# A change to a kernel

A Trainium2 kernel in raw Bass. Each change is traced through the code before it is run; then its result is given, and at the end why.

## The inputs

From the reference program:

~~~python
D_MODEL = 1024
BATCH = 1
SEQ = 512
DEPTH = 1
HEAD_DIM = 64
NSA_HEADS = 8
NSA_KV_HEADS = 2
NSA_REP = NSA_HEADS // NSA_KV_HEADS
CMP_LEN = 32
CMP_STRIDE = 16
CMP_HID = 256
SEL_LEN = 64
SEL_TOPN = 16
WINDOW = 512
SEL_FORCE = 1e4
MLA_HEADS = 8
Q_LORA = 256
KV_LORA = 128
QK_NOPE = 64
QK_ROPE = 32
V_DIM = 64
ROPE_THETA = 10000.0
N_BUCKETS = 32
MAX_DISTANCE = 2048
PEER_HEADS = 8
PEER_NKEYS = 128
PEER_EXPERTS = PEER_NKEYS * PEER_NKEYS
PEER_QDIM = 256
PEER_TOPK = 16
PEER_CHUNK = 128
Q_BLOCK = 128
EPS = 1e-6
NEG = -1e30
NSA_WIDTH = NSA_HEADS * HEAD_DIM
MLA_WIDTH = MLA_HEADS * V_DIM
KV_WIDTH = NSA_KV_HEADS * HEAD_DIM
IN_SIZES = (NSA_WIDTH,) + (KV_WIDTH,) * 6 + (3 * NSA_HEADS, Q_LORA, KV_LORA, QK_ROPE)
IN_TOTAL = NSA_WIDTH + 6 * KV_WIDTH + 3 * NSA_HEADS + Q_LORA + KV_LORA + QK_ROPE
kernel_name = "hymba_nsa_mla_peer_block"
_drawn_inputs = setup_inputs
def setup_inputs(seed: int = 0) -> dict:
    key = jax.random.key(seed)
    k = jax.random.split(key, 26)
    L = DEPTH
    def nrm(kk, shape, scale):
        return jax.random.normal(kk, shape, jnp.float32) * scale
    def gain(kk, shape):
        return 1.0 + 0.05 * jax.random.normal(kk, shape, jnp.float32)
    positions = (jnp.arange(SEQ, dtype=jnp.int32)[None, :]
                 + jax.random.randint(k[1], (BATCH, 1), 0, 4096, dtype=jnp.int32))
    return {
        "x": nrm(k[0], (BATCH, SEQ, D_MODEL), 1.0),
        "positions": positions,
        "norm1_g": gain(k[2], (L, D_MODEL)),
        "w_in": nrm(k[3], (L, D_MODEL, IN_TOTAL), D_MODEL ** -0.5),
        "cmp_pos": nrm(k[4], (L, CMP_LEN, HEAD_DIM), 0.1),
        "cmp_k_w1": nrm(k[5], (L, CMP_LEN * HEAD_DIM, CMP_HID), (CMP_LEN * HEAD_DIM) ** -0.5),
        "cmp_k_w2": nrm(k[6], (L, CMP_HID, HEAD_DIM), CMP_HID ** -0.5),
        "cmp_v_w1": nrm(k[7], (L, CMP_LEN * HEAD_DIM, CMP_HID), (CMP_LEN * HEAD_DIM) ** -0.5),
        "cmp_v_w2": nrm(k[8], (L, CMP_HID, HEAD_DIM), CMP_HID ** -0.5),
        "t5_bias": nrm(k[9], (N_BUCKETS, NSA_HEADS), 0.5),
        "q_norm_g": gain(k[10], (L, Q_LORA)),
        "w_q_up": nrm(k[11], (L, Q_LORA, MLA_HEADS * (QK_NOPE + QK_ROPE)), Q_LORA ** -0.5),
        "kv_norm_g": gain(k[12], (L, KV_LORA)),
        "w_kv_up": nrm(k[13], (L, KV_LORA, MLA_HEADS * (QK_NOPE + V_DIM)), KV_LORA ** -0.5),
        "grp_norm_nsa": gain(k[14], (L, NSA_WIDTH)),
        "grp_norm_mla": gain(k[15], (L, MLA_WIDTH)),
        "w_out": nrm(k[16], (L, NSA_WIDTH + MLA_WIDTH, D_MODEL), (NSA_WIDTH + MLA_WIDTH) ** -0.5),
        "norm2_g": gain(k[17], (L, D_MODEL)),
        "peer_wq": nrm(k[18], (L, D_MODEL, PEER_HEADS * PEER_QDIM), D_MODEL ** -0.5),
        "peer_keys1": nrm(k[19], (L, PEER_NKEYS, PEER_QDIM // 2), (PEER_QDIM // 2) ** -0.5),
        "peer_keys2": nrm(k[20], (L, PEER_NKEYS, PEER_QDIM // 2), (PEER_QDIM // 2) ** -0.5),
        "peer_u": nrm(k[21], (L, PEER_EXPERTS, D_MODEL), D_MODEL ** -0.5),
        "peer_v": nrm(k[22], (L, PEER_EXPERTS, D_MODEL), PEER_HEADS ** -0.5),
        "final_g": gain(k[23], (D_MODEL,)),
    }
def setup_inputs(seed=0):
    import zlib
    import numpy as np
    out = dict(_drawn_inputs(seed))
    spreads = {}
    factors = {}
    for name, (base, spread) in spreads.items():
        noise = np.random.default_rng([zlib.crc32(name.encode()), seed]).standard_normal(out[name].shape)
        drawn = base * np.exp(spread * noise) if base else spread * noise
        out[name] = jnp.asarray(drawn.astype(out[name].dtype))
    for name, factor in factors.items():
        out[name] = (out[name] * factor).astype(out[name].dtype)
    return out
~~~

## The kernel

This version passes the check below. Parts that the changes do not touch are left out, as marked.

~~~python
from contextlib import ExitStack
import numpy as np
import concourse.bass as bass
from concourse import mybir
F32 = mybir.dt.float32
F32R = mybir.dt.float32r
BF16 = mybir.dt.bfloat16
I32 = mybir.dt.int32
U32 = mybir.dt.uint32
ALU = mybir.AluOpType
ACT = mybir.ActivationFunctionType
X = mybir.AxisListType.X
P = 128
D = 1024
S = 512
# ... lines 16 to 18 left out
HEADS = 8
GROUPS = 2
NSA_W = HEADS * DH
CMP_LEN, CMP_STRIDE, CMP_HID = 32, 16, 256
# ... lines 23 to 26 left out
HALF = ROPE // 2
# ... lines 28 to 39 left out
NKEYS = 128
TOPK = 16
PH = 8
GT = QT - 1
DT = GT * P
SLOTS = PH * TOPK
# ... lines 46 to 52 left out
class Region:
    def __init__(self, nc, start, end):
        self.nc, self.at, self.end = nc, start, end
    def take(self, name, shape, dt=F32):
        size = int(np.prod(shape[1:])) * (2 if dt == BF16 else 4)
        tensor = self.nc.alloc_sbuf_tensor_at(name, shape, dt, offset=self.at)
        self.at += (size + 31) // 32 * 32
        assert self.at <= self.end, (name, self.at, self.end)
        return tensor
# ... lines 62 to 69 left out
def project(nc, io, m, psum):
    with ExitStack() as ctx:
        sb = m.scratch().take
        m.spent = []
        def sem(name):
            m.spent.append(ctx.enter_context(nc.semaphore(name)))
            return m.spent[-1]
        early = m.early()
        h_hi = early.take("hn_hi", [P, KD, S], F32R)
        h_lo = early.take("hn_lo", [P, KD, S], F32R)
        early = m.early()
        part = early.take("part", [P, 4, QT, HEADS, HALF])
# ... lines 82 to 129 left out
        step, red_ok, trig_ok, gate_e = sem("rope_step"), sem("red_ok"), sem("trig_ok"), sem("gate_e")
# ... lines 131 to 159 left out
        def _(pool):
# ... lines 161 to 167 left out
            pool.affine_select(out=m.mask[:, S - P:S], in_=m.mask[:, S - P:S], compare_op=ALU.is_ge, fill=NEG,
                               base=0, pattern=[[-1, P]], channel_multiplier=1)
            pool.affine_select(out=m.seen[:, :], in_=m.seen[:, :], compare_op=ALU.is_ge, fill=0.0,
                               base=-(CMP_LEN - 1), pattern=[[0, 1]], channel_multiplier=1).then_inc(ones_ok, 1)
# ... lines 172 to 277 left out
        def _(dve):
            chain = [0]
            def link(ins):
                chain[0] += 1
                ins.then_inc(step, 1)
                dve.wait_ge(step, chain[0])
# ... lines 284 to 362 left out
            def blocks():
                dve.wait_ge(pair_ok, 128)
                for c in range(2):
                    for g in range(GROUPS):
                        raw = pairs[:, c, g, :]
                        raw = bass.AP(tensor=raw.tensor, offset=raw.offset,
# ... lines 369 to 537 left out
def attend(nc, io, m, psum):
# ... lines 539 to 547 left out
    with ExitStack() as ctx:
        sb = m.scratch().take
        def sem(name):
            return ctx.enter_context(nc.semaphore(name))
# ... lines 552 to 555 left out
        top = sb("top", [P, n_units, 4])
# ... lines 557 to 706 left out
        def _(dve):
            chain = [0]
            def link(ins):
                chain[0] += 1
                ins.then_inc(c_step, 1)
                dve.wait_ge(c_step, chain[0])
            def factor(u):
                i, b, h = units[u]
                dve.wait_ge(e_ok, u + 1)
                gate = m.gate[:, i, :].rearrange("p (h b) -> p b h", b=3)
# ... lines 717 to 772 left out
def output(nc, io, m, psum):
    with ExitStack() as ctx:
        sb = m.scratch().take
        def sem(name):
            return ctx.enter_context(nc.semaphore(name))
# ... lines 778 to 871 left out
        def _(pe):
# ... lines 873 to 900 left out
            for t in range(QT):
                pe.wait_ge(y_dg, t + 1)
                for k in range(KD):
                    mm = pe.matmul(psum[:, k, t * P:(t + 1) * P], m.x[:, t, k * P:(k + 1) * P], scale[:, t, :],
                                   start=True, stop=True)
                    if t == QT - 1:
# ... lines 907 to 912 stand in the diff
class Chain:
    def __init__(self, dve, step, pause):
        self.dve, self.step, self.pause, self.n = dve, step, pause, 0
    def link(self, ins, before_max=False):
        self.n += 1
        ins.then_inc(self.step, 1)
# ... lines 919 to 950 stand in the diff
            return ctx.enter_context(nc.semaphore(name))
        raw, keys = m.wq_raw, m.keys
# ... lines 953 to 962 left out
        def _(pool):
            pool.tensor_tensor(m.h_raw[:, :, :], m.h_hi[:, :, 0:DT].bitcast(F32), m.h_lo[:, :, 0:DT].bitcast(F32),
                               ALU.add).then_inc(m.hraw_ok, 1)
# ... lines 966 to 992 left out
        def _(dve):
            def split(h, c):
                dve.wait_ge(hi_ok, 2 * h + 1 + c)
                dve.tensor_tensor(lo[:, c].rearrange("p k n -> p (k n)"), raw[:, c].rearrange("p k n -> p (k n)"),
                                  hi[:, c].rearrange("p k n -> p (k n)").bitcast(F32), ALU.subtract).then_inc(lo_ok, 1)
            def scores(h, c):
                dve.wait_ge(s_mm, 2 * h + 1 + c)
                for t in range(QT):
                    ins = dve.tensor_copy(peer_score(m, t, h, c), psum[:, 2 + c, t * P:(t + 1) * P])
                ins.then_inc(s_ok, 1)
            chain = Chain(dve, r_step, m.pause)
            split(0, 0)
            split(0, 1)
            for h in range(rounds):
                if h + 1 < rounds:
                    for c in range(2):
                        split(h + 1, c)
# ... lines 1010 to 1017 stand in the diff
                for c in range(2):
                    pe.wait_ge(lo_ok, 2 * h + 1 + c)
                    if not first:
# ... lines 1021 to 1034 left out
N_TILES = NKEYS
ROUNDS = N_TILES // 2
QUAD = 4
CHUNK = P
CHUNKS = DT // CHUNK
QUADS = CHUNK // QUAD
U_BUFS = 4
# ... lines 1042 to 1068 stand in the diff
    for (a, x), (b, y) in zip(points, points[1:]):
# ... lines 1070 to 1075 stand in the diff
    return sum(u_buf(j) == u_buf(i) for j in range(i + 1))
def u_before(i):
    return max((j for j in range(i) if u_buf(j) == u_buf(i)), default=None)
def experts(nc, io, m, psum):
    with ExitStack() as ctx:
        sb = m.scratch().take
        def sem(name):
            return ctx.enter_context(nc.semaphore(name))
# ... lines 1084 to 1088 left out
        lo_ok = sem("ulo_ok")
        a_out, w_out = m.a_out, m.w_out
        r_step, routed_ok, g_exp, g_norm, slot_mm, slots_ok = (
            sem("r_step"), sem("routed_ok"), sem("g_exp"), sem("g_norm"), sem("slot_mm"), sem("slots_ok"))
        hot_ok, is1_ok, w_mm, w_ok = sem("hot_ok"), sem("is1_ok"), sem("w_mm"), sem("w_ok")
        iota_ok = sem("iota_ok")
        eid_ok, dot_ok, sact_ok, coef_ok = sem("eid_ok"), sem("dot_ok"), sem("sact_ok"), sem("coef_ok")
        ug_in = [sem(f"ug_in{k}") for k in range(U_RING)]
        block = ctx.enter_context(nc.Block())
        own = slice(SLOTS, 2 * SLOTS)
        def raw(i):
# ... lines 1100 to 1102 left out
        def _(sp):
            def load(i):
                j = u_before(i)
                if j is not None and j < WHOLE:
                    sp.wait_ge(a_mm, j + 1)
                elif j is not None:
                    sp.wait_ge(lo_ok, j - WHOLE + 1)
                sp.dma_start(raw(i), io.uT[i]).then_inc(raw_in[u_buf(i)], 16)
            def store(i):
                sp.wait_ge(a_ok, i + 1)
                sp.dma_start(io.acts[i], act_out[:, i % 2, :]).then_inc(a_out[i % 2], 16)
            load(2)
            for i in range(N_TILES):
                if i + 3 < N_TILES:
                    load(i + 3)
                if i == N_TILES - 2:
                    for c in range(2):
                        sp.wait_ge(lo_ok, N_TILES - 6 + c - WHOLE + 1)
                        sp.dma_start(m.v_first[:, c, :, DT:S],
                                     io.v[c * P:(c + 1) * P, :].rearrange("p (k n) -> p k n", k=KD)
# ... lines 1123 to 1135 stand in the diff
            pool.wait_ge(eid_ok, 1)
            for s in range(SLOTS):
                k = s % U_RING
                if s >= U_RING:
                    pool.wait_ge(dot_ok, s - U_RING + 1)
# ... lines 1141 to 1144 left out
        def _(act):
            def split(i):
                act.wait_ge(raw_in[u_buf(i)], 16 * u_loads(i))
                act.activation(hi[:, i % 2], raw(i), ACT.Copy).then_inc(hi_ok, 1)
            def gelu(i):
# ... lines 1150 to 1152 left out
                act.activation(act_out[:, c, :], psum[:, c, 0:DT], ACT.Gelu).then_inc(a_ok, 1)
            def soften(n, first, count):
                act.wait_ge(routed_ok, n)
                cols = slice(first * SLOTS, (first + count) * SLOTS)
                act.activation(m.routed[:, 2, cols], m.routed[:, 2, cols], ACT.Exp).then_inc(g_exp, 1)
# ... lines 1158 to 1166 stand in the diff
                    split(i + 1)
# ... lines 1168 to 1190 stand in the diff
            link = chain.link
# ... lines 1192 to 1208 stand in the diff
                g3 = m.routed[:, 2, part * SLOTS:(part + 1) * SLOTS].rearrange("p (u k) -> p u k", k=TOPK)
                link(dve.tensor_reduce(m.gsum[:, 0, :], g3, X, ALU.add))
# ... lines 1211 to 1221 stand in the diff
                def twice(x):
                    return x.unsqueeze(2).to_broadcast([P, CHUNK, 2])
                for c in range(2):
                    dve.tensor_copy(m.slot_key[:, c], twice(psum[:, 4, c * P:(c + 1) * P]))
                src = psum[:, 4, 2 * P:3 * P]
                link(dve.tensor_copy(m.slot_gate[:, 0], twice(src)))
                for n in range(1, 3):
                    link(dve.tensor_tensor(m.slot_rest[:, :], src, m.slot_gate[:, n - 1, :, 0], ALU.subtract))
                    ins = dve.tensor_copy(m.slot_gate[:, n], twice(m.slot_rest[:, :]))
                    if n == 1:
                        link(ins)
                    src = m.slot_rest[:, :]
                ins.then_inc(slots_ok, 1)
                dve.wait_ge(slots_ok, ch + 1)
            def dot(s):
                k = s % U_RING
                dve.wait_ge(ug_in[k], 16 * (s // U_RING) + 16)
                dve.tensor_tensor_reduce(m.u_rows[:, k, :], m.u_rows[:, k, :], m.h_tok[:, :], 1.0, 0.0,
                                         ALU.mult, ALU.add, m.sdot[:, s:s + 1]).then_inc(dot_ok, 1)
            def rest(i):
                dve.wait_ge(hi_ok, i - WHOLE + 1)
                dve.tensor_tensor(lo[:, i % 2], raw(i), hi[:, i % 2].bitcast(F32), ALU.subtract).then_inc(lo_ok, 1)
            def hots(q):
                cols = slice(q % QUADS * QUAD, (q % QUADS + 1) * QUAD)
                if q >= 2:
                    dve.wait_ge(w_mm, q - 1)
                def each(x):
                    return x[:, cols, :].unsqueeze(2).to_broadcast([P, QUAD, NKEYS // 2, 2])
                def pairs(x):
                    return x.rearrange("p t (a b) -> p t a b", b=2)
                iota = m.iota_pairs[:, :, :].unsqueeze(1).to_broadcast([P, QUAD, NKEYS // 2, 2])
                dve.tensor_tensor(pairs(m.is1[:, q % 2]), iota, each(m.slot_key[:, 0]), ALU.is_equal
                                  ).then_inc(is1_ok, 1)
                dve.tensor_tensor(pairs(m.hot2[:, q % 2]), iota, each(m.slot_key[:, 1]), ALU.is_equal)
                dve.wait_ge(is1_ok, q + 1)
                for g in range(3):
                    ins = dve.tensor_tensor(pairs(m.hot1[:, q % 2, g]), pairs(m.is1[:, q % 2]), each(m.slot_gate[:, g]),
# ... lines 1259 to 1299 stand in the diff
        @block.tensor
        def _(pe):
            def tile(i):
                c = i % 2
                if i < WHOLE:
                    pe.wait_ge(raw_in[u_buf(i)], 16 * u_loads(i))
                else:
                    pe.wait_ge(lo_ok, i - WHOLE + 1)
                if i >= 2:
                    pe.wait_ge(a_ok, i - 1)
                if i < WHOLE:
                    for k in range(KD):
                        mm = pe.matmul(psum[:, c, 0:DT], raw(i)[:, k, :], m.h_raw[:, k, :], start=(k == 0), stop=(k == KD - 1))
                else:
                    mm = product3(pe, psum[:, c, 0:DT], hi[:, c], lo[:, c], m.h_hi[:, :, 0:DT], m.h_lo[:, :, 0:DT])
                mm.then_inc(a_mm, 1)
            def turn(ch):
                pe.wait_ge(g_norm, ch + 1)
                if ch:
                    pe.wait_ge(slots_ok, ch)
# ... lines 1320 to 1322 left out
            def gates(q):
                if q >= 2:
                    pe.wait_ge(w_ok, q - 1)
# ... lines 1326 to 1328 left out
                        mm = pe.matmul(psum[:, 2 + q % 2, j * P:(j + 1) * P], m.hot2[:, q % 2, j, :],
                                       m.hot1[:, q % 2, g, j, :], start=(g == 0), stop=(g == 2))
# ... lines 1331 to 1341 stand in the diff
        def sem(name):
# ... lines 1343 to 1349 stand in the diff
        stat = sb("fstat", [P, 4, QT])
# ... lines 1351 to 1362 stand in the diff
        vg_in = [sem(f"vg_in{k}") for k in range(V_RING)]
# ... lines 1364 to 1395 stand in the diff
            sp.wait_ge(f_out, 16 * QT)
        @block.gpsimd
        def _(pool):
# ... lines 1399 to 1405 left out
            for c in range(2):
                pool.wait_ge(vlo_ok[c], 1)
                pool.wait_ge(m.a_out[c], 16 * ROUNDS)
# ... lines 1409 to 1411 left out
        def _(act):
            def split(r, c, first=False):
# ... lines 1414 to 1417 left out
                else:
                    act.wait_ge(o_mm, 2 * r - 1 + c)
                    act.activation(hi[:, c, :], raw[:, c, :], ACT.Copy).then_inc(vhi_ok, 1)
                act.wait_ge(wa_ok, 2 * r + 1 + c)
                act.activation(wa_hi[:, c, :], wa[:, c, :], ACT.Copy).then_inc(wahi_ok, 1)
# ... lines 1423 to 1427 left out
            for i, t in enumerate(order):
# ... lines 1429 to 1431 left out
                else:
                    act.wait_ge(vlo_ok[0], ROUNDS)
                act.activation(junk, x2[:, t, :], ACT.Square, accum_out=stat[:, 0, t:t + 1]).then_inc(f_sq, 1)
                act.wait_ge(f_var, i + 1)
                act.activation(stat[:, 2, t:t + 1], stat[:, 1, t:t + 1], ACT.Sqrt).then_inc(f_std, 1)
        @block.vector
# ... lines 1438 to 1451 stand in the diff
                                  hi[:, c, :].bitcast(F32).rearrange("p (k n) -> p k n", k=KD), ALU.subtract
                                  ).then_inc(vlo_ok[c], 1)
# ... lines 1454 to 1456 left out
            def accumulate(s):
# ... lines 1458 to 1463 left out
                return dve.scalar_tensor_tensor(out=x2[:, GT, :], in0=v_rows[k][:, :], scalar=m.coef[:, s:s + 1],
                                                in1=x2[:, GT, :], op0=ALU.mult, op1=ALU.add)
            for j in range(N_TILES):
                weigh(j)
# ... lines 1468 to 1474 stand in the diff
                dve.tensor_tensor(xt, psum[:, 2 * t:2 * t + 2, :], xt, ALU.add).then_inc(f_add, 1)
            for i, t in enumerate(order):
# ... lines 1477 to 1484 left out
                dve.scalar_tensor_tensor(out=x2[:, t, :], in0=x2[:, t, :], scalar=stat[:, 3, t:t + 1], in1=fg[:, :],
                                         op0=ALU.mult, op1=ALU.mult).then_inc(f_ok, 1)
        @block.tensor
        def _(pe):
            def tile(r, c, first=False, last=False):
                pe.wait_ge(vlo_ok[c], r + 1)
                pe.wait_ge(walo_ok, 2 * r + 1 + c)
                for t in range(GT):
                    ts = slice(t * P, (t + 1) * P)
                    for b in range(2):
                        bs = slice(b * S, (b + 1) * S)
                        for n, (w, v) in enumerate(((wa_hi, hi), (wa_hi, lo), (wa_lo, hi))):
                            mm = pe.matmul(psum[:, 2 * t + b, :], w[:, c, ts], v[:, c, bs],
                                           start=(first and n == 0), stop=(last and n == 2), skip_group_check=True)
                    if last:
                        mm.then_inc(t_mm, 1)
                if not last:
                    mm.then_inc(o_mm, 1)
# ... lines 1503 to 1509 left out
def hymba_peer_layer(nc, io):
    KB = 1024
    m = Memory()
    base = (nc.sbuf_base + 63) // 64 * 64
    end = nc.sbuf_usable_end
    shared = base + 1 * KB + 64
    late = shared + 32 * KB
    rows = late + 16 * KB
# ... lines 1518 to 1524 stand in the diff
    m.x = Region(nc, rows, rest).take("x_rows", [P, QT, D])
    kept = Region(nc, rest, end)
# ... lines 1527 to 1534 left out
    m.gate = kept.take("gate", [P, QT, 3 * HEADS])
# ... lines 1536 to 1552 left out
    with ExitStack() as own:
# ... lines 1554 to 1561 left out
        m.scratch = lambda: Region(nc, kept.at, end)
        early = m.early()
# ... lines 1564 to 1566 left out
        m.scratch = lambda: Region(nc, attend_free, tail)
# ... lines 1568 to 1573 left out
        dense_at = late
        after = late + 2 * NKEYS * CHUNK * 4
        first = Region(nc, after, tail)
        m.h_tok = first.take("h_tok", [P, D])
        work = first.at
        m.wq_raw = first.take("wq_raw", [P, 2, KD, P])
        m.keys = first.take("keysT", [P, 2, NKEYS])
# ... lines 1581 to 1607 stand in the diff
        u_at = end // 32 * 32 - 8 * KB
        act_bytes, h_bytes = 2 * DT * 4, KD * DT * 4
        m.u_raw = Region(nc, u_at, end).take("u_raw", [P, 2, KD, P])
        m.hraw_ok = own.enter_context(nc.semaphore("hraw_ok"))
# ... lines 1612 to 1614 left out
        slots = Region(nc, work, u_at)
        m.eid = slots.take("eid", [P, SLOTS], U32)
        m.sdot = slots.take("sdot", [P, SLOTS])
        m.sact = m.sdot
# ... lines 1619 to 1622 left out
        m.iota_pairs = slots.take("iota_pairs", [P, NKEYS // 2, 2], BF16)
        m.is1 = slots.take("is1", [P, 2, QUAD, NKEYS], BF16)
        m.hot2 = slots.take("hot2", [P, 2, QUAD, NKEYS], BF16)
# ... lines 1626 to 1635 stand in the diff
        experts(nc, io, m, psum)
        m.scratch = lambda: Region(nc, kept_to, end)
# ... lines 1638 to 1646 left out
def layout(inputs):
# ... lines 1648 to 1658 left out
    q, kc, vc, ks, vs, kw, vw, gates, cq, ckv, kr = cuts
# ... lines 1660 to 1678 left out
        "w_out": tiles(a["w_out"][0]),
# ... lines 1680 to 1688 left out
class Dram:
    def __init__(self, nc, arrays):
# ... lines 1691 to 1693 left out
        def scratch(name, shape):
            return nc.dram_tensor(name, shape, F32, kind="Internal").ap()
# ... lines 1696 to 1710 left out
        self.w_out = given("w_out")
# ... lines 1712 to 1718 left out
        self.final_g = given("final_g")
        self.bias_rows = scratch("bias_rows", (HEADS, BIAS_L))
# ... lines 1721 to 1727 stand in the diff
    from concourse.bass_utils import run_bass_kernel_spmd
    arrays = layout(inputs)
# ... lines 1730 to 1733 left out
~~~

## The check

Each version is built for the chip and then run in the instruction-level simulator with its race detector on. The run must end, and the outputs must be finite and agree with the reference within bounds. A version can fail by a data race, a semaphore race, a deadlock, NaN or inf, wrong values, a read of memory that it has not written, or a refusal by the build. The simulator fills memory that was never written with NaN and refuses most reads of bytes that still belong to an earlier tile.

## Change 1, to the kernel above

~~~diff
--- before.py
+++ after.py
@@ -907,6 +907,10 @@
                         mm.then_inc(yT_mm, 1)
 LOW = -3.0e38
 ROUTE_STEPS = 4
+PAIRS = PH // 2
+LATE_PAIRS = 1
+WIDE_TO = TOPK + 7 * 8
+CANDS = WIDE_TO + 8
 def peer_score(m, t, h, c):
     part, at = {GT: (m.ps_early, 0), 0: (m.ps_early, 1), 1: (m.ps_late, 0), 2: (m.ps_late, 1)}[t]
     return part[:, (at * PH + h) * 2 + c, :]
@@ -919,32 +923,47 @@
         self.dve.wait_ge(self.step, self.n)
         if before_max:
             self.dve.memset(self.pause[:, :], 0.0)
-def route(dve, chain, m, t, h, step):
+def route(dve, chain, m, t, pair, step):
     link = chain.link
-    sides = (peer_score(m, t, h, 0), peer_score(m, t, h, 1))
+    heads = (2 * pair, 2 * pair + 1)
+    sides = [(n, h, c, 2 * n + c, peer_score(m, t, h, c)) for n, h in enumerate(heads) for c in range(2)]
     if step == 0:
-        dve.max(m.best[:, 0, 0:8], sides[0])
-        link(dve.max(m.best[:, 1, 0:8], sides[1]), True)
-        for c, x in enumerate(sides):
-            dve.max_index(m.where[:, c, h, 0:8], m.best[:, c, 0:8], x)
-            ins = dve.match_replace(m.cur2[:, c, :], m.best[:, c, 0:8], x, LOW)
+        for n, h, c, k, x in sides:
+            ins = dve.max(m.best[:, c, n, 0:8], x)
+        link(ins, True)
+        for n, h, c, k, x in sides:
+            dve.max_index(m.where[:, c, h, 0:8], m.best[:, c, n, 0:8], x)
+            ins = dve.match_replace(m.cur2[:, k, :], m.best[:, c, n, 0:8], x, LOW)
         link(ins, True)
     elif step == 1:
-        dve.max(m.best[:, 0, 8:16], m.cur2[:, 0, :])
-        link(dve.max(m.best[:, 1, 8:16], m.cur2[:, 1, :]), True)
-        for c in range(2):
-            ins = dve.max_index(m.where[:, c, h, 8:16], m.best[:, c, 8:16], m.cur2[:, c, :])
+        for n, h, c, k, x in sides:
+            ins = dve.max(m.best[:, c, n, 8:16], m.cur2[:, k, :])
+        link(ins, True)
+        for n, h, c, k, x in sides:
+            ins = dve.max_index(m.where[:, c, h, 8:16], m.best[:, c, n, 8:16], m.cur2[:, k, :])
         link(ins)
     elif step == 2:
-        link(dve.tensor_tensor(m.cand[:, :].rearrange("p (a b) -> p a b", a=TOPK),
-                               m.best[:, 0, :].unsqueeze(2).to_broadcast([P, TOPK, TOPK]),
-                               m.best[:, 1, :].unsqueeze(1).to_broadcast([P, TOPK, TOPK]), ALU.add), True)
-        link(dve.max(m.ctop[:, h, 0:8], m.cand[:, :]), True)
-        dve.max_index(m.cpos[:, h, 0:8], m.ctop[:, h, 0:8], m.cand[:, :])
-        link(dve.match_replace(m.cand2[:, :], m.ctop[:, h, 0:8], m.cand[:, :], LOW), True)
+        one, two = m.best[:, 0], m.best[:, 1]
+        dve.tensor_tensor(m.cand[:, :, 0:TOPK], one[:, :, 0:1].to_broadcast([P, 2, TOPK]), two, ALU.add)
+        dve.tensor_tensor(m.cand[:, :, TOPK:WIDE_TO].rearrange("p n (a b) -> p n a b", b=8),
+                          one[:, :, 1:8].unsqueeze(3).to_broadcast([P, 2, 7, 8]),
+                          two[:, :, 0:8].unsqueeze(2).to_broadcast([P, 2, 7, 8]), ALU.add)
+        link(dve.tensor_tensor(m.cand[:, :, WIDE_TO:CANDS], one[:, :, 8:TOPK],
+                               two[:, :, 0:1].to_broadcast([P, 2, 8]), ALU.add), True)
+        for n, h in enumerate(heads):
+            ins = dve.max(m.ctop[:, h, 0:8], m.cand[:, n, :])
+        link(ins, True)
+        for n, h in enumerate(heads):
+            dve.max_index(m.cpos[:, h, 0:8], m.ctop[:, h, 0:8], m.cand[:, n, :])
+            ins = dve.match_replace(m.cand2[:, n, :], m.ctop[:, h, 0:8], m.cand[:, n, :], LOW)
+        link(ins, True)
     else:
-        link(dve.max(m.ctop[:, h, 8:16], m.cand2[:, :]), True)
-        link(dve.max_index(m.cpos[:, h, 8:16], m.ctop[:, h, 8:16], m.cand2[:, :]), True)
+        for n, h in enumerate(heads):
+            ins = dve.max(m.ctop[:, h, 8:16], m.cand2[:, n, :])
+        link(ins, True)
+        for n, h in enumerate(heads):
+            ins = dve.max_index(m.cpos[:, h, 8:16], m.ctop[:, h, 8:16], m.cand2[:, n, :])
+        link(ins, True)
 def peer_scores(nc, io, m, psum):
     with ExitStack() as ctx:
         def sem(name):
@@ -1010,8 +1029,9 @@
                 for c in range(2):
                     scores(h, c)
                 dve.wait_ge(s_ok, 2 * h + 2)
-                for step in range(ROUTE_STEPS):
-                    route(dve, chain, m, GT, h, step)
+                if h % 2 and h // 2 < PAIRS - LATE_PAIRS:
+                    for step in range(ROUTE_STEPS):
+                        route(dve, chain, m, GT, h // 2, step)
         @block.tensor
         def _(pe):
             def turn(h, first):
@@ -1042,27 +1062,27 @@
 U_RING = 7
 V_RING = 5
 ORDER = (0, 2, 1)
-WHOLE = 64
-TURN_AT = (18, 68, 111)
-STRETCH = 40
-RESTS = (5, 10)
-TAIL_QUADS = 2
+WHOLE = 60
+PART = 32
+PARTS = CHUNK // PART
+PART_QUADS = PART // QUAD
+FIRST_QUAD = 17
+DENSER = 108
+SPARSER = 56
 EARLY_DOTS = 6
-DOTS_AT = ((TURN_AT[0], EARLY_DOTS), (TURN_AT[0] + STRETCH, 78), (TURN_AT[1], 80), (TURN_AT[1] + STRETCH - 2, SLOTS))
-STEPS_AT = (((TURN_AT[0], 0), (TURN_AT[0] + STRETCH - 4, PH * 4)),
-            ((TURN_AT[0] + STRETCH, 0), (TURN_AT[1] + 6, PH * 4)))
+DOTS_BY = 76
+def quad_tile(q):
+    if q < SPARSER:
+        return FIRST_QUAD + q * (DENSER - FIRST_QUAD) // SPARSER
+    return DENSER + (q - SPARSER) // 2
+TURN_AT = tuple(quad_tile(ch * QUADS) - 1 for ch in range(CHUNKS))
+DOTS_AT = ((TURN_AT[0], EARLY_DOTS), (WHOLE, DOTS_BY), (DENSER, SLOTS))
+STEPS_AT = (((TURN_AT[0], 0), (TURN_AT[1] - 4, PAIRS * ROUTE_STEPS)),
+            ((TURN_AT[1], 0), (TURN_AT[2] - 4, PAIRS * ROUTE_STEPS)))
 def chunk_at(ch):
     return (1, 0, 1)[ch]
 def quads_of(i):
-    for ch in range(2):
-        k = i - TURN_AT[ch]
-        if 1 <= k <= STRETCH:
-            g, k = divmod(k - 1, 10)
-            if k + 1 in RESTS:
-                return []
-            return [ch * QUADS + g * 8 + [j for j in range(10) if j + 1 not in RESTS].index(k)]
-    k = i - TURN_AT[2] - 1
-    return [2 * QUADS + k * TAIL_QUADS + b for b in range(TAIL_QUADS)] if k >= 0 else []
+    return [q for q in range(CHUNKS * QUADS) if quad_tile(q) == i]
 def due(points, i):
     if i <= points[0][0]:
         return points[0][1]
@@ -1070,6 +1090,8 @@
         if i <= b:
             return x + -(-(y - x) * (i - a) // (b - a))
     return points[-1][1]
+def gates_of(io, first, count):
+    return io.gates.rearrange("q b a t -> b q a t")[:, :, first:first + count, :]
 def u_buf(i):
     return i % U_BUFS if i < N_TILES - 4 else i % 2
 def u_loads(i):
@@ -1123,13 +1145,14 @@
                                      ).then_inc(m.v_in[c], 16)
                         sp.wait_ge(a_out[c], 16)
                         sp.wait_ge(dot_ok, SLOTS)
-                        sp.dma_start(m.acts_in[:, c, :], io.acts[c]).then_inc(m.ag_in[c], 16)
-                        sp.wait_ge(w_out, 32)
-                        sp.dma_start(m.gates_in[:, c, :], io.gates[c]).then_inc(m.ag_in[c], 16)
+                        sp.dma_start(m.acts_in[:, c, :], io.acts[c]).then_inc(m.a_in[c], 16)
+                    for part in range(PARTS):
+                        sp.wait_ge(w_out[part], 16)
+                    sp.dma_start(m.gates_in[:, :, :, :], gates_of(io, 0, 2)).then_inc(m.g_in[0], 16)
                 store(i)
         @block.gpsimd
         def _(pool):
-            pool.iota(m.iota[:, :], pattern=[[1, TOPK]], base=0, channel_multiplier=0,
+            pool.iota(m.iota[:, :, :], pattern=[[1, TOPK], [0, TOPK]], base=0, channel_multiplier=0,
                       allow_small_or_imprecise_dtypes=True).then_inc(iota_ok, 1)
             pool.iota(m.iota_pairs[:, :, :], pattern=[[2, NKEYS // 2], [1, 2]], base=0, channel_multiplier=0,
                       allow_small_or_imprecise_dtypes=True).then_inc(iota_ok, 1)
@@ -1158,9 +1181,13 @@
             def evict(q):
                 ch, n = divmod(q, QUADS)
                 act.wait_ge(w_mm, q + 1)
-                act.activation(m.dense[:, chunk_at(ORDER[ch]), :, n * QUAD:(n + 1) * QUAD].rearrange("p a t -> p t a"),
+                part, j = divmod(n, PART_QUADS)
+                if ch == 1 and j == 0:
+                    act.wait_ge(w_out[part], 16)
+                if ch == 2 and n == 2 * PART_QUADS:
+                    act.wait_ge(dot_ok, SLOTS)
+                act.activation(m.dense[:, chunk_at(ORDER[ch]), part, :, j * QUAD:(j + 1) * QUAD].rearrange("p a t -> p t a"),
                                psum[:, 2 + q % 2, :].rearrange("p (t a) -> p t a", t=QUAD), ACT.Copy).then_inc(w_ok, 1)
-            half = NKEYS // 2
             for i in range(N_TILES):
                 act.wait_ge(a_mm, i + 1)
                 if i == WHOLE - 1:
@@ -1168,23 +1195,18 @@
                 if WHOLE - 1 <= i < N_TILES - 2:
                     split(i + 2)
                 gelu(i)
-                if i == TURN_AT[0] - 1:
+                if i == TURN_AT[0] - 3:
                     soften(2, 0, 2)
-                if i in (TURN_AT[1] - 1, TURN_AT[2] - 1):
-                    soften(2 + TURN_AT.index(i + 1), 1, 1)
-                if i == TURN_AT[1]:
-                    act.wait_ge(w_out, 32)
-                if i == TURN_AT[2]:
-                    act.wait_ge(dot_ok, SLOTS)
-                    act.wait_ge(slots_ok, CHUNKS)
-                    act.activation(m.sact[:, :], m.sdot[:, :], ACT.Gelu).then_inc(sact_ok, 1)
+                if i + 3 in TURN_AT[1:]:
+                    soften(2 + TURN_AT.index(i + 3), 1, 1)
                 for q in quads_of(i):
                     evict(q)
-                    if q == QUADS - 1:
-                        act.wait_ge(w_ok, QUADS)
-                        for b in range(2):
-                            act.dma_start(io.gates[b * half:(b + 1) * half, :, :].rearrange("a b t -> b a t"),
-                                          m.dense[:, chunk_at(0), b * half:(b + 1) * half, :]).then_inc(w_out, 16)
+                    if q < QUADS and (q + 1) % PART_QUADS == 0:
+                        part = q // PART_QUADS
+                        act.wait_ge(w_ok, q + 1)
+                        act.dma_start(io.gates[part], m.dense[:, chunk_at(ORDER[0]), part]).then_inc(w_out[part], 16)
+            act.wait_ge(dot_ok, SLOTS)
+            act.activation(m.sact[:, :], m.sdot[:, :], ACT.Gelu).then_inc(sact_ok, 1)
         @block.vector
         def _(dve):
             chain = Chain(dve, r_step, m.pause)
@@ -1192,17 +1214,34 @@
             def pick(part):
                 cpos = m.cpos[:, :, :].rearrange("p h k -> p (h k)")
                 cols = slice(part * SLOTS, (part + 1) * SLOTS)
-                dve.tensor_scalar(m.rc[:, 0, :], cpos, 4, None, ALU.logical_shift_right)
-                dve.tensor_copy(m.wheref[:, :, :, :], m.where[:, :, :, :])
-                link(dve.tensor_scalar(m.rc[:, 1, :], cpos, 15, None, ALU.bitwise_and))
+                row, col = m.rcf[:, 0, :], m.rcf[:, 1, :]
+                over, first, far, near = (m.decode[:, n, :] for n in range(4))
+                dve.tensor_scalar(m.rc[:, 0, :], cpos, 3, None, ALU.logical_shift_right)
+                dve.tensor_copy(m.wheref[:, :, :, :], m.where[:, :, :, :].rearrange("p c h k -> p c (h k)").unsqueeze(3
+                                ).to_broadcast([P, 2, SLOTS, 2]))
+                link(dve.tensor_scalar(m.rc[:, 1, :], cpos, 7, None, ALU.bitwise_and))
                 link(dve.tensor_copy(m.rcf[:, :, :], m.rc[:, :, :]))
+                dve.tensor_scalar(first, row, 1.0, 8.0, ALU.is_equal, ALU.mult)
+                dve.tensor_scalar(far, row, -1.0, 0.0, ALU.add, ALU.max)
+                link(dve.scalar_tensor_tensor(out=near, in0=row, scalar=8.0, in1=col, op0=ALU.mult, op1=ALU.add))
+                link(dve.tensor_scalar(over, near, -float(WIDE_TO), 0.0, ALU.add, ALU.max))
+                dve.tensor_tensor(m.rcb[:, 0, :], far, over, ALU.add)
+                link(dve.tensor_tensor(near, col, over, ALU.subtract))
+                link(dve.tensor_tensor(m.rcb[:, 1, :], near, first, ALU.add))
+                whole = m.pick[:, :, :, :].rearrange("p h a k -> p h (a k)")
+                paired = m.pick[:, :, :, :].rearrange("p h a (k two) -> p (h a) k two", two=2)
                 for c in range(2):
-                    link(dve.tensor_tensor(m.pick[:, :, :], m.rcf[:, c, :].unsqueeze(2).to_broadcast([P, SLOTS, TOPK]),
-                                           m.iota[:, :].unsqueeze(1).to_broadcast([P, SLOTS, TOPK]), ALU.is_equal))
-                    p4 = m.pick[:, :, :].rearrange("p (h k) a -> p h k a", h=PH)
-                    link(dve.tensor_tensor(p4, p4, m.wheref[:, c].unsqueeze(2).to_broadcast([P, PH, TOPK, TOPK]),
-                                           ALU.mult))
-                    link(dve.tensor_reduce(m.routed[:, c, cols], m.pick[:, :, :], X, ALU.add))
+                    link(dve.tensor_tensor(m.pick[:, :, :, :],
+                                           m.rcb[:, c, :].rearrange("p (h k) -> p h k", h=PH).unsqueeze(2
+                                           ).to_broadcast([P, PH, TOPK, TOPK]),
+                                           m.iota[:, :, :].unsqueeze(1).to_broadcast([P, PH, TOPK, TOPK]), ALU.is_equal))
+                    link(dve.tensor_tensor(paired, paired,
+                                           m.wheref[:, c].unsqueeze(2).to_broadcast([P, SLOTS, TOPK // 2, 2]), ALU.mult))
+                    for n in (8, 4, 2):
+                        link(dve.tensor_tensor(whole[:, :, 0:n * TOPK], whole[:, :, 0:n * TOPK],
+                                               whole[:, :, n * TOPK:2 * n * TOPK], ALU.add))
+                    link(dve.tensor_tensor(m.routed[:, c, cols].rearrange("p (h k) -> p h k", h=PH),
+                                           whole[:, :, 0:TOPK], whole[:, :, TOPK:2 * TOPK], ALU.add))
                 dve.tensor_tensor(m.routed[:, 2, cols].rearrange("p (h k) -> p h k", h=PH), m.ctop[:, :, :],
                                   m.ctop[:, :, 0:1].to_broadcast([P, PH, TOPK]), ALU.subtract).then_inc(routed_ok, 1)
             def normalise(part, out):
@@ -1211,11 +1250,12 @@
                 link(dve.reciprocal(m.gsum[:, 1, :], m.gsum[:, 0, :]))
                 return dve.tensor_tensor(out.rearrange("p (u k) -> p u k", k=TOPK), g3,
                                          m.gsum[:, 1, :].unsqueeze(2).to_broadcast([P, PH, TOPK]), ALU.mult)
-            def slots(ch):
+            def gate_rows(ch):
                 dve.wait_ge(g_exp, ch + 1)
                 normalise(1, m.routed[:, 2, own]).then_inc(g_norm, 1)
                 if ch == 0:
                     link(normalise(0, m.sgate[:, :]))
+            def slots(ch):
                 dve.wait_ge(slot_mm, ch + 1)
                 if ch:
                     dve.wait_ge(hot_ok, ch * QUADS)
@@ -1259,41 +1299,38 @@
                                             ALU.mult)
                 ins.then_inc(hot_ok, 1)
             dve.wait_ge(iota_ok, 2)
+            for pair in range(PAIRS - LATE_PAIRS, PAIRS):
+                for step in range(ROUTE_STEPS):
+                    route(dve, chain, m, GT, pair, step)
             pick(0)
             link(dve.scalar_tensor_tensor(out=m.eid[:, :], in0=m.routed[:, 0, 0:SLOTS], scalar=float(NKEYS),
                                           in1=m.routed[:, 1, 0:SLOTS], op0=ALU.mult, op1=ALU.add))
             dve.tensor_copy(m.pause[:, :], m.ctop[:, 0, 0:1]).then_inc(eid_ok, 1)
-            for h in range(PH):
+            for pair in range(PAIRS):
                 for step in range(ROUTE_STEPS):
-                    route(dve, chain, m, ORDER[0], h, step)
+                    route(dve, chain, m, ORDER[0], pair, step)
             pick(1)
             dve.wait_ge(m.htok_ok, 1)
             s, step = 0, [0, 0]
-            for i in range(TURN_AT[0], N_TILES):
-                if i == TURN_AT[0]:
-                    while s < EARLY_DOTS:
-                        dot(s)
-                        s += 1
-                if i <= TURN_AT[2]:
-                    for q in quads_of(i):
-                        hots(q)
+            for i in range(TURN_AT[0] - 1, N_TILES):
                 if i >= WHOLE:
                     rest(i)
-                if i > TURN_AT[2]:
-                    for q in quads_of(i):
-                        hots(q)
+                for q in quads_of(i):
+                    hots(q)
+                if i in TURN_AT:
+                    slots(TURN_AT.index(i))
                 for ch in range(2):
                     while step[ch] < due(STEPS_AT[ch], i):
                         route(dve, chain, m, ORDER[ch + 1], step[ch] // ROUTE_STEPS, step[ch] % ROUTE_STEPS)
                         step[ch] += 1
-                        if step[ch] == PH * ROUTE_STEPS:
+                        if step[ch] == PAIRS * ROUTE_STEPS:
                             pick(1)
-                while s < due(DOTS_AT, i):
+                while i >= TURN_AT[0] and s < due(DOTS_AT, i):
                     dot(s)
                     s += 1
-                if i in TURN_AT:
-                    slots(TURN_AT.index(i))
-            assert s == SLOTS and step == [PH * ROUTE_STEPS] * 2
+                if i + 1 in TURN_AT:
+                    gate_rows(TURN_AT.index(i + 1))
+            assert s == SLOTS and step == [PAIRS * ROUTE_STEPS] * 2
             dve.wait_ge(sact_ok, 1)
             dve.tensor_tensor(m.coef[:, :], m.sact[:, :], m.sgate[:, :], ALU.mult).then_inc(coef_ok, 1)
             dve.wait_ge(coef_ok, 1)
@@ -1331,11 +1368,17 @@
                 mm.then_inc(w_mm, 1)
             pe.wait_ge(m.hraw_ok, 1)
             for i in range(N_TILES):
-                tile(i)
                 if i in TURN_AT:
                     turn(TURN_AT.index(i))
+                tile(i)
                 for q in quads_of(i):
                     gates(q)
+GROUP = 4
+def group_of(j):
+    return (j + 2) // GROUP
+def group_tiles(g):
+    first = max(GROUP * g - 2, 0)
+    return first, min(GROUP * g + 2, N_TILES) - first
 def combine(nc, io, m, psum):
     with ExitStack() as ctx:
         sb = m.scratch().take
@@ -1343,7 +1386,7 @@
             return ctx.enter_context(nc.semaphore(name))
         hi = sb("v_hi", [P, 2, D], F32R)
         lo = sb("v_lo", [P, 2, D], F32R)
-        acts, gates = m.acts_in, m.gates_in
+        acts = m.acts_in
         wa = sb("wa", [P, 2, DT])
         wa_hi = sb("wa_hi", [P, 2, DT], F32R)
         wa_lo = sb("wa_lo", [P, 2, DT], F32R)
@@ -1351,12 +1394,14 @@
         raw = sb("v_raw", [P, 2, D])
         early = m.early()
         x2 = early.take("x2_back", [P, QT, D])
+        shared = early.at
         fg = early.take("final_gain", [P, D])
+        gates = Region(nc, shared, early.at).take("gates", [P, 2, PARTS, GROUP, PART])
         v_rows = [early.take(f"v_rows{k}", [P, D]) for k in range(3)]
         v_rows += [sb(f"v_rows{k}", [P, D]) for k in range(3, V_RING)]
         junk = raw[:, 0, :]
         v_in, x2_in = m.v_in, sem("x2_in")
-        ag_in = m.ag_in
+        a_in, g_in = m.a_in, m.g_in
         vhi_ok, wa_ok, wahi_ok, walo_ok, o_mm = (
             sem("vhi_ok"), sem("wa_ok"), sem("wahi_ok"), sem("walo_ok"), sem("o2_mm"))
         vlo_ok = [sem("vlo_ok0"), sem("vlo_ok1")]
@@ -1364,32 +1409,37 @@
         acc_ok = sem("acc_ok")
         t_mm, f_add, f_sq, f_var, f_std, f_rs, f_ok, f_out = (
             sem("tile_mm"), sem("f_add"), sem("f_sq"), sem("f_var"), sem("f_std"), sem("f_rs"), sem("f_ok"), sem("f_out"))
-        rest_in = sem("rest_in")
+        rest_in, fg_in = sem("rest_in"), sem("fg_in")
         block = ctx.enter_context(nc.Block())
         order = [GT] + list(range(GT))
         x2_dram = io.x2.rearrange("(t p) d -> p t d", p=P)
         @block.sync
         def _(sp):
-            def load(r, c):
-                sp.wait_ge(vlo_ok[c], r)
-                sp.dma_start(raw[:, c, :], io.v[bass.ds((2 * r + c) * P, P), :]).then_inc(v_in[c], 16)
-                sp.wait_ge(wa_ok, 2 * r - 1 + c)
-                sp.dma_start(acts[:, c, :], io.acts[bass.ds(2 * r + c, 1)].rearrange("o p n -> p (o n)")
-                             ).then_inc(ag_in[c], 16)
-                sp.dma_start(gates[:, c, :], io.gates[bass.ds(2 * r + c, 1)].rearrange("o p n -> p (o n)")
-                             ).then_inc(ag_in[c], 16)
-            sp.wait_ge(vlo_ok[0], 1)
+            def load(j):
+                c = j % 2
+                sp.wait_ge(vlo_ok[c], j // 2)
+                sp.dma_start(raw[:, c, :], io.v[j * P:(j + 1) * P, :]).then_inc(v_in[c], 16)
+                sp.wait_ge(wa_ok, j - 1)
+                sp.dma_start(acts[:, c, :], io.acts[j]).then_inc(a_in[c], 16)
+            def load_gates(g):
+                first, count = group_tiles(g)
+                if g >= 3:
+                    sp.wait_ge(wa_ok, sum(group_tiles(g - 2)))
+                sp.dma_start(gates[:, g % 2, :, 0:count, :], gates_of(io, first, count)).then_inc(g_in[g % 2], 16)
+            for c in range(2):
+                sp.wait_ge(vlo_ok[c], 1)
+            load_gates(1)
             sp.dma_start(x2[:, GT, :], x2_dram[:, GT, :]).then_inc(x2_in, 16)
             for c in range(2):
                 sp.wait_ge(m.a_out[c], 16 * ROUNDS)
-            with sp.Fori(1, ROUNDS // 2) as r:
-                for c in range(2):
-                    load(r, c)
-            sp.dma_start(x2[:, 0:GT, :], x2_dram[:, 0:GT, :]).then_inc(rest_in, 16)
-            sp.dma_start(fg[:, :], io.final_g.partition_broadcast(P)).then_inc(rest_in, 16)
-            with sp.Fori(ROUNDS // 2, ROUNDS) as r:
-                for c in range(2):
-                    load(r, c)
+            for j in range(2, N_TILES):
+                load(j)
+                if j % GROUP == 0:
+                    load_gates(j // GROUP + 1)
+                if j == N_TILES // 2:
+                    sp.dma_start(x2[:, 0:GT, :], x2_dram[:, 0:GT, :]).then_inc(rest_in, 16)
+            sp.wait_ge(wa_ok, N_TILES)
+            sp.dma_start(fg[:, :], io.final_g.partition_broadcast(P)).then_inc(fg_in, 16)
             for i, t in enumerate(order):
                 sp.wait_ge(f_ok, i + 1)
                 sp.dma_start(io.out.rearrange("(t p) d -> t p d", p=P)[t], x2[:, t, :]).then_inc(f_out, 16)
@@ -1438,14 +1488,18 @@
         def _(dve):
             def weigh(j):
                 c = j % 2
-                dve.wait_ge(ag_in[c], 32 * (j // 2) + 32)
+                g = group_of(j)
+                dve.wait_ge(a_in[c], 16 * (j // 2) + 16)
+                dve.wait_ge(g_in[g % 2], 16 * (g // 2) + 16)
+                gate = m.gates_in[:, :, j, :] if g == 0 else gates[:, g % 2, :, j - group_tiles(g)[0], :]
                 if j >= 2:
                     dve.wait_ge(walo_ok, j - 1)
                     dve.wait_ge(wahi_ok, j - 1)
-                dve.tensor_tensor(wa[:, c, 0:CHUNK], acts[:, c, 0:CHUNK], gates[:, c, :], ALU.mult)
-                dve.tensor_tensor(wa[:, c, CHUNK:DT].rearrange("p (o t) -> p o t", o=2),
-                                  acts[:, c, CHUNK:DT].rearrange("p (o t) -> p o t", o=2), m.dense[:, :, j, :],
-                                  ALU.mult).then_inc(wa_ok, 1)
+                dve.tensor_tensor(wa[:, c, 0:CHUNK].rearrange("p (q t) -> p q t", t=PART),
+                                  acts[:, c, 0:CHUNK].rearrange("p (q t) -> p q t", t=PART), gate, ALU.mult)
+                dve.tensor_tensor(wa[:, c, CHUNK:DT].rearrange("p (o q t) -> p o q t", o=2, t=PART),
+                                  acts[:, c, CHUNK:DT].rearrange("p (o q t) -> p o q t", o=2, t=PART),
+                                  m.dense[:, :, :, j, :], ALU.mult).then_inc(wa_ok, 1)
                 dve.wait_ge(vhi_ok, j + 1)
                 src = m.v_first[:, c, :, DT:S] if j < 2 else raw[:, c, :].rearrange("p (k n) -> p k n", k=KD)
                 dve.tensor_tensor(lo[:, c, :].rearrange("p (k n) -> p k n", k=KD), src,
@@ -1468,7 +1522,8 @@
                 if j:
                     accumulate(j - 1).then_inc(acc_ok, 1)
             accumulate(SLOTS - 1).then_inc(f_add, 1)
-            dve.wait_ge(rest_in, 32)
+            dve.wait_ge(rest_in, 16)
+            dve.wait_ge(fg_in, 16)
             def add(t):
                 dve.wait_ge(t_mm, t + 1)
                 xt = x2[:, t, :].rearrange("p (b n) -> p b n", b=2)
@@ -1518,7 +1573,6 @@
     rest = rows + 16 * KB
     top = Region(nc, base, shared)
     m.eye = top.take("eye", [P, P])
-    m.iota = top.take("iota", [P, TOPK])
     m.sgate = top.take("sgate", [P, SLOTS])
     m.early = lambda: Region(nc, shared, late)
     m.late = lambda: Region(nc, late, rows)
@@ -1581,27 +1635,32 @@
         m.htok_ok = own.enter_context(nc.semaphore("htok_ok"))
         m.scratch = lambda: Region(nc, rest, after)
         output(nc, io, m, psum)
-        m.dense = Region(nc, dense_at, after).take("dense", [P, 2, NKEYS, CHUNK])
-        before = Region(nc, dense_at, dense_at + 64 * KB)
-        m.u_rows = before.take("u_rows", [P, U_RING, D])
+        m.dense = Region(nc, dense_at, after).take("dense", [P, 2, PARTS, NKEYS, PART])
+        before = Region(nc, dense_at, dense_at + 32 * KB)
         m.ps_late = before.take("ps_late", [P, 2 * PH * 2, NKEYS])
-        asked = Region(nc, dense_at, dense_at + U_RING * 4 * KB)
+        rows_at = dense_at + 32 * KB
+        fetched = Region(nc, rows_at, dense_at + 64 * KB)
+        m.u_rows = fetched.take("u_rows", [P, U_RING, D])
+        m.pick = fetched.take("pick", [P, PH, TOPK, TOPK], BF16)
+        asked = Region(nc, rows_at, rows_at + U_RING * 4 * KB)
         m.wq_hi = asked.take("wq_hi", [P, 2, KD, P], F32R)
         m.wq_lo = asked.take("wq_lo", [P, 2, KD, P], F32R)
         m.qp = asked.take("qp", [P, 2, S])
         m.ps_early = Region(nc, dense_at + 64 * KB, after).take("ps_early", [P, 2 * PH * 2, NKEYS])
-        m.cur2 = before.take("cur2", [P, 2, NKEYS])
-        m.best = before.take("best", [P, 2, TOPK])
+        m.cur2 = before.take("cur2", [P, 4, NKEYS])
+        m.best = before.take("best", [P, 2, 2, TOPK])
         m.where = before.take("where", [P, 2, PH, TOPK], U32)
-        m.wheref = before.take("wheref", [P, 2, PH, TOPK])
-        m.cand = before.take("cand", [P, TOPK * TOPK])
-        m.cand2 = before.take("cand2", [P, TOPK * TOPK])
+        m.wheref = before.take("wheref", [P, 2, SLOTS, 2], BF16)
+        m.cand = before.take("cand", [P, 2, CANDS])
+        m.cand2 = before.take("cand2", [P, 2, CANDS])
         m.ctop = before.take("ctop", [P, PH, TOPK])
         m.cpos = before.take("cpos", [P, PH, TOPK], U32)
         m.rc = before.take("rc", [P, 2, SLOTS], U32)
         m.rcf = before.take("rcf", [P, 2, SLOTS])
+        m.decode = before.take("decode", [P, 4, SLOTS])
+        m.rcb = before.take("rcb", [P, 2, SLOTS], BF16)
+        m.iota = before.take("iota", [P, TOPK, TOPK], BF16)
         m.pause = before.take("pause", [P, 1])
-        m.pick = before.take("pick", [P, SLOTS, TOPK])
         m.gsum = before.take("gsum", [P, 2, PH])
         m.routed = before.take("routed", [P, 3, 2 * SLOTS])
         m.slot_rest = before.take("slot_rest", [P, P])
@@ -1626,10 +1685,11 @@
         m.hot1 = slots.take("hot1", [P, 2, 3, QUAD, NKEYS], BF16)
         ahead = Region(nc, after, work)
         m.acts_in = ahead.take("acts_in", [P, 2, DT])
-        m.gates_in = ahead.take("gates_in", [P, 2, CHUNK])
+        m.gates_in = ahead.take("gates_in", [P, PARTS, 2, PART])
         m.a_out = [own.enter_context(nc.semaphore("a_out0")), own.enter_context(nc.semaphore("a_out1"))]
-        m.w_out = own.enter_context(nc.semaphore("w_out"))
-        m.ag_in = [own.enter_context(nc.semaphore("ag_in0")), own.enter_context(nc.semaphore("ag_in1"))]
+        m.w_out = [own.enter_context(nc.semaphore(f"w_out{part}")) for part in range(PARTS)]
+        m.a_in = [own.enter_context(nc.semaphore("a_in0")), own.enter_context(nc.semaphore("a_in1"))]
+        m.g_in = [own.enter_context(nc.semaphore("g_in0")), own.enter_context(nc.semaphore("g_in1"))]
         m.v_in = [own.enter_context(nc.semaphore("v_in0")), own.enter_context(nc.semaphore("v_in1"))]
         assert slots.at <= u_at - act_bytes - 16 * KB
         m.scratch = lambda: Region(nc, u_at - act_bytes - 16 * KB, u_at)
@@ -1721,7 +1781,7 @@
         self.bias_rep = scratch("bias_rep", (P, HEADS * BIAS_L))
         self.x2 = scratch("x2", (S, D))
         self.acts = scratch("acts", (NKEYS, P, DT))
-        self.gates = scratch("gates", (NKEYS, P, CHUNK))
+        self.gates = scratch("gates", (PARTS, P, NKEYS, PART))
         self.out = nc.dram_tensor("out", (S, D), F32, kind="ExternalOutput").ap()
 def kernel(**inputs):
     import concourse.bacc as bacc
~~~

### Trace

1. Hunks in order.
   - Constants `PAIRS`, `WIDE_TO` = 16+56 = 72, `CANDS` = 80.
   - `route` handles two heads and touches `best`, `cur2`, `cand`, `cand2`, `where`, `ctop`, `cpos`.
   - `peer_scores` routes three pairs and leaves one.
   - Schedule: `WHOLE` 60, `quad_tile`, `TURN_AT`, `DOTS_AT`, `STEPS_AT`.
   - `gates_of`. SP prefetch uses `a_in`, `g_in`, `w_out[part]`. `iota` is 2-D.
   - ACT: `evict` by part, `soften` three tiles early, stores per part, `sact` at the end.
   - DVE: `pick` rewritten, `gate_rows` split from `slots`, loop reordered. PE: `turn` before `tile`.
   - `combine`: unrolled SP loop, grouped gates over the bytes of `fg`, `fg_in`.
   - Memory: `before` shrinks to 32 KB, `pick` joins `u_rows`, `dense` and `io.gates` gain a part axis.

2. Can the 80 candidates miss a winner? Both lists descend, so a winner (a,b) needs (a+1)(b+1) ≤ 16. Row 0 keeps 16 columns, rows 1..7 keep 8, rows 8..15 keep column 0. All cases are covered.

3. Decode by hand.
   - Position 13: 13>>3 = 1, `far` = 0, `first` = 8, column 5+8 = 13.
   - Position 16: 2, `far` = 1, column 0. Position 71: 8, `far` = 7, column 7.
   - Position 75: 9, `far` = 8, `over` = 3, row 11, column 3-3 = 0.
   - `near` is linked before `over` reads it, and `over` before both consumers. Every value is below 128, exact in bf16.

4. `pick` layout. The mask is 1 where `rcb[h,k]` equals a. `paired` is [P,128,8,2] and multiplies by `wheref[h*16+a]`. Halving with n = 8, 4, 2 and then 16+16 columns sums over a. One nonzero term survives, so bf16 adds are exact. Each operand has at most three free dims; the existing `hots` operands have three.

5. `route` hazards. Several instructions precede each `link`, and the wait is on the last. VectorE is strict FIFO and the increment fires on completion, so the earlier ones are finished too. `cur2` has four rows for k = 2n+c. `best[:, c, n]` matches `one` and `two` as [P,2,16]. The pair h//2 runs at odd h after `s_ok` reaches 2h+2, so both heads' scores exist. The last GT pair is read from `ps_early` in the next block, and that region has no earlier writer there.

6. Bytes of `before`, limit 32768: `ps_late` 16384, `cur2` 18432, `best` 18688, `where` 19712, `wheref` 20736, `cand` 21376, `cand2` 22016, `ctop` 22528, `cpos` 23040, `rc` 24064, `rcf` 25088, `decode` 27136, `rcb` 27648, `iota` 28160, `pause` 28192, `gsum` 28256, `routed` 31328, `slot_rest` 31840. It fits. `fetched`: 28672+4096 = 32768, exactly the limit and allowed by `<=`. `asked` needs 20 KB at `rows_at`, clear of `before`.

7. Turns. `quad_tile(0)` = 17, (31) = 67, (32) = 17+52 = 69, (63) = 111, (64) = 112, (95) = 127. `TURN_AT` = (16, 68, 111). All 96 quads have a tile. At 111 DVE runs `hots(62)` and `hots(63)` before `slots(2)`, so its wait for `hot_ok` 64 is satisfied.

8. Can the early soften deadlock? ACT at 13 waits `routed_ok` 2, reached before DVE's loop. DVE at 15 waits `g_exp` 1 in `gate_rows(0)`, and PE before tile 16 waits `g_norm` 1. Next turn: steps finish at i = 64 and ACT waits `routed_ok` 3 at 65. `rest(64)` needs `hi_ok` 5, given by `split(64)` at ACT 62. DVE 67 needs `hi_ok` 8, from `split(67)` at ACT 65, issued before that iteration's soften. Last: steps end at 107 and ACT waits 4 at 108. `rest(111)` needs `split(111)` at ACT 109. No cycle.

9. Two quads per tile. `hots(63)` at 111 waits `w_mm` 62, from gates(61) at PE 110, which waits `w_ok` 60, from evict(59) at ACT 109. Each is an earlier iteration. Gates(95) waits evict(93) at tile 126, also earlier.

10. Does the third chunk overwrite live bytes? `chunk_at(ORDER[2])` = 0, so parts 0 and 1 cover the 32 KB of `before`, and the old `slots_ok` wait is gone. Evict(64) waits `w_mm` 65. That needs `hot_ok` 65, which DVE reaches only after `dve.wait_ge(slots_ok, ch + 1)` in `slots(2)`, the last reader of `slot_rest`. PE's `turn(2)` read of `routed` precedes that matmul and matmuls complete in order. Routing ended at 107. Parts 2 and 3 hold `u_rows` and `pick`; `ch == 2 and n == 2 * PART_QUADS` waits for all 128 dots, which are issued by 108. The declarations of `slot_key` and `slot_gate` are not shown, but the `before` list is printed in full to `slot_rest` and does not hold them.

11. First chunk stores. At q = 7, 15, 23, 31 ACT waits `w_ok` q+1, then stores one part. Evict of chunk 2, on the same `dense[:, 1]`, waits `w_out[part]` 16 at j = 0, one semaphore per store. Shapes agree at [128,128,32].

12. `WHOLE` = 60. `rest(i)` waits for `split(i)`, which ACT does after `a_mm` i-1, so `lo[i%2]` is free of tile i-2. The first split comes after `a_mm` 60, hence after the last read of `h_raw`. `u_buf` does not depend on `WHOLE`. Dots reach 128 at 108.

13. SP prefetch at 126. `acts_in` and `gates_in` take 3072+1024 = 4096 bytes over `h_tok`; `sp.wait_ge(dot_ok, SLOTS)` precedes both. All four `w_out` waits precede the DRAM read.

14. Combine gates. Groups: 0 = tiles 0–1, 1 = 2–5, 2 = 6–9, 32 = 126–127. SP issues group 1 first, then j//4+1 at j = 4..124, reaching 32. Group 3 reuses buffer 1 after `wa_ok` 6, group 4 buffer 0 after 10. Waits are `16 * (g // 2) + 16`: group 2 wants 32 on `g_in[0]`, where the prefetch gave 16. Each earlier transfer has been waited for before the next on its semaphore is issued, so no count mixes. Does weigh(6) stall? Group 2 is issued after load(4), which needs only `wa_ok` 3.

15. Gate and `fg` bytes: 2·4·4·32·4 = 4096, equal to `fg`. `fg` loads after `wa_ok` 128 and DVE waits `fg_in`. SP now waits both `vlo_ok` before group 1, so neither `v_first` half is still being read; weigh(0) and weigh(1) need no load from this block, so that wait resolves.

16. Weigh shapes are [P,4,32] and [P,2,4,32]; time index part·32 + j·4 agrees with flat columns. The `sact` Gelu at ACT's end waits all dots; DVE waits `sact_ok` after its last quad, which needs no ACT work later than that.

17. Weighing: no fault found. The riskiest access is the third chunk's eviction over `before`; it is closed by the `slots_ok` wait on DVE followed by `hot_ok` and `w_mm`. Remaining doubt lies in left-out lines and builder checks. The forecast is a pass.

Verdict before the run: it passes the check (chance of passing: 83 in 100).

### Result

The version passed the check. It also gave the right result on a Trainium2 chip.

## Why change 1 passed

A near version failed with a data race:

~~~text
RaceCondition: Single-core race (core 0)
WRITE(gates_12850) without proper synchronization with prior op WRITE(v_first_4365) that updates v_in1 to 16, but this WRITE only waited on v_in1 >= 0. Both are SDMA packets (numbered per (queue, engine) ring, over the whole run, in the order their producers registered them): prior is packets on HWDGE queue of SP (qSPDynamicHW) engines 0,1,2,3,4,5,6,7,8,9,10,11,12,13,14,15 (#319 on engine 0); current is packets on HWDGE queue of SP (qSPDynamicHW) engines 0,1,2,3,4,5,6,7,8,9,10,11,12,13,14,15 (#324 on engine 0): same ring (engine 0), but no packet from #319 up to (not including) #324 carries DM [cut]
[cut]
~~~

From that version to this one:

~~~diff
--- before.py
+++ after.py
@@ -1427,6 +1427,7 @@
                     sp.wait_ge(wa_ok, sum(group_tiles(g - 2)))
                 sp.dma_start(gates[:, g % 2, :, 0:count, :], gates_of(io, first, count)).then_inc(g_in[g % 2], 16)
+            for c in range(2):
+                sp.wait_ge(vlo_ok[c], 1)
             load_gates(1)
-            sp.wait_ge(vlo_ok[0], 1)
             sp.dma_start(x2[:, GT, :], x2_dram[:, GT, :]).then_inc(x2_in, 16)
             for c in range(2):
~~~

The weakest point is the first gates load in `combine`. `gates` is taken from `Region(nc, shared, early.at)`, the bytes of `final_gain`, and the near version's message shows that a write there conflicts with `v_first`, which SP filled earlier in `experts` under `m.v_in[c]`.

In the near version `load_gates(1)` came first and `sp.wait_ge(vlo_ok[0], 1)` only after it. Nothing on SP covered half 1. The message says so: WRITE(gates) against WRITE(v_first) "that updates v_in1 to 16", while the later write "only waited on v_in1 >= 0". Both DMAs ran on the same SP rings, and the Trainium skill's DMA page states that two DMAs through one engine are not ordered; only the full completion count is.

This version waits `vlo_ok[c]` for both c before `load_gates(1)`. Each increment follows the DVE subtract that reads `m.v_first[:, c, :, DT:S]` for j < 2, after `vhi_ok`. The ACT wait on `v_in` before its first split is likely, since those lines are left out. So the half has landed and been read by ACT and DVE before the bytes are overwritten. The wait cannot block: weigh(0) and weigh(1) use prefetched acts and gates.

The trace in hindsight. The forecast was right. Step 15 decided it: both `vlo_ok` waits stand before group 1, and the near version's race is what they prevent. Step 17 ranked another access, the eviction over `before`, as riskiest; no run shown bears on that ranking.

Step 14 is false in "which needs only wa_ok 3": load(4) also waits `vlo_ok[0]` at 2, from `sp.wait_ge(vlo_ok[c], j // 2)`. weigh(2) supplies it, so weigh(6) still does not stall.

Steps 8 and 10 misdate the end of routing. `due` rounds up, so the 16 steps of the first `STEPS_AT` entry are done at i = 62, not 64, and those of the second at i = 105, not 107. Both ends are earlier than the trace says, so its ordering conclusions stand.

The byte sums (31840 and 32768), the tiles (16, 68, 111), the decode values and the group counts recount correctly. Step 10 on `slot_key` and `slot_gate`, and step 15 on the place of `v_first`, rested on left-out lines. The pass settles the doubt about builder checks.

To carry over. When a change reuses the bytes of a prefetched buffer for a new DMA destination, check that the issuing queue is ordered behind the last reader of every half of the old buffer that the new destination overlaps before that DMA; sharing a queue with the DMA that filled the buffer does not order the two writes.
